# A change to a kernel

A Trainium2 kernel in Tile for eight cores. Each change is traced through the code before it is run; then its result is given, and at the end why.

## The inputs

From the reference program:

~~~python
D_MODEL = 1024
BATCH = 1
SEQ = 1024
DEPTH = 1
N_META = 16
MIX_WIDTH = D_MODEL
MIX_A = MIX_WIDTH // 2
MIX_B = MIX_WIDTH - MIX_A
N_POOL_GROUPS = 4
POOL_GROUP_DIM = MIX_A // N_POOL_GROUPS
POOL_WINDOWS = (2, 4, 8, 16)
N_CONV_HEADS = 8
CONV_WIDTH = 3
MIX_IN = MIX_A + 3 * MIX_B
N_PEER_HEADS = 8
N_KEYS = 128
N_EXPERTS = N_KEYS * N_KEYS
D_QUERY = 256
D_QUERY_HALF = D_QUERY // 2
PEER_TOPK = 16
TOKEN_BLOCK = 128
EPS = 1e-6
kernel_name = "hymba_pool_shortconv_peer_layer"
_drawn_inputs = setup_float32
def setup_float32(seed: int = 0) -> dict:
    key = jax.random.key(0)
    ks = jax.random.split(key, 16)
    f32 = jnp.float32
    nrm = lambda k, shape, scale: jax.random.normal(k, shape, f32) * scale
    gain = lambda k, shape: 1.0 + 0.02 * jax.random.normal(k, shape, f32)
    return {
        "x": jax.random.normal(ks[0], (BATCH, SEQ, D_MODEL), f32),
        "meta_tokens": nrm(ks[1], (N_META, D_MODEL), 1.0),
        "norm_mix_g": gain(ks[2], (DEPTH, D_MODEL)),
        "w_in": nrm(ks[3], (DEPTH, D_MODEL, MIX_IN), D_MODEL ** -0.5),
        "pool_w": nrm(ks[4], (DEPTH, N_POOL_GROUPS, POOL_GROUP_DIM, POOL_GROUP_DIM), POOL_GROUP_DIM ** -0.5),
        "pool_scale": 1.0 + 0.1 * jax.random.normal(ks[5], (DEPTH, MIX_A), f32),
        "conv_w": nrm(ks[6], (DEPTH, CONV_WIDTH, MIX_B), CONV_WIDTH ** -0.5),
        "norm_a_g": gain(ks[7], (DEPTH, MIX_A)),
        "norm_b_g": gain(ks[8], (DEPTH, MIX_B)),
        "w_out": nrm(ks[9], (DEPTH, MIX_WIDTH, D_MODEL), MIX_WIDTH ** -0.5),
        "norm_ffn_g": gain(ks[10], (DEPTH, D_MODEL)),
        "w_query": nrm(ks[11], (DEPTH, D_MODEL, N_PEER_HEADS * D_QUERY), D_MODEL ** -0.5),
        "sub_keys": nrm(ks[12], (DEPTH, N_PEER_HEADS, 2, N_KEYS, D_QUERY_HALF), D_QUERY_HALF ** -0.5),
        "expert_u": nrm(ks[13], (DEPTH, N_EXPERTS, D_MODEL), D_MODEL ** -0.5),
        "expert_v": nrm(ks[14], (DEPTH, N_EXPERTS, D_MODEL), 0.5),
        "norm_final_g": gain(ks[15], (D_MODEL,)),
    }
def setup_float32(seed=0):
    import zlib
    import numpy as np
    out = dict(_drawn_inputs(seed))
    spreads = {}
    factors = {'meta_tokens': 2.734,
     'norm_a_g': 30.076,
     'norm_b_g': 31.472,
     'norm_final_g': 23.553,
     'norm_ffn_g': 16.868}
    for name, (base, spread) in spreads.items():
        noise = np.random.default_rng([zlib.crc32(name.encode()), seed]).standard_normal(out[name].shape)
        drawn = base * np.exp(spread * noise) if base else spread * noise
        out[name] = __import__('jax').numpy.asarray(drawn.astype(out[name].dtype))
    for name, factor in factors.items():
        out[name] = (out[name] * factor).astype(out[name].dtype)
    return out
def setup_inputs():
    return {k: jnp.asarray(v).astype(jnp.bfloat16) for k, v in setup_float32(0).items()}
~~~

## The kernel

This version passes the check below. Parts that the changes do not touch are left out, as marked.

~~~python
from concourse import mybir
import concourse.bass as bass
from concourse.masks import make_identity
AF = mybir.ActivationFunctionType
OP = mybir.AluOpType
BF = mybir.dt.bfloat16
F32 = mybir.dt.float32
I32 = mybir.dt.int32
U32 = mybir.dt.uint32
GROUPS = [list(range(8))]
FGROUPS = [(0, 1, 2, 3), (4, 5), (6,), (7,)]
EPS = 1e-6
G0 = 17
def input_shard_spec():
    a = ("core_a", "core_b", "hbm")
    return {"expert_u": (None, a, None), "expert_v": (None, a, None)}
def kernel(tc, ins, outs):
    nc = tc.nc
    out = outs[0]
    with tc.sbuf_pool(name="cst", bufs=1) as cst, \
         tc.sbuf_pool(name="big", bufs=1) as big, \
         tc.psum_pool(name="ps", bufs=2) as psp:
        def acc_tile(shape, name):
            return psp.tile(shape, F32, name=name, tag="acc", bufs=4)
        def tr_tile(shape, name, dt=BF):
            return psp.tile(shape, dt, name=name, tag="tr", bufs=2)
        def g_tile(shape, name, dt=F32):
            return psp.tile(shape, dt, name=name, tag="gg", bufs=2)
        ENG = mybir.EngineType
        chc = cst.tile([128, 32], F32, name="chc")
        gfc = cst.tile([128, 16], F32, name="gfc")
        xfT = cst.tile([128, 2, 8, 64], BF, name="xfT")
        gT = cst.tile([128, 3, 128], BF, name="gT")
        skT = cst.tile([128, 16, 128], BF, name="skT")
        ident = cst.tile([128, 128], BF, name="ident")
        identf = cst.tile([128, 128], F32, name="identf")
        onesb = cst.tile([128, 128], BF, name="onesb")
        mhalf = cst.tile([128, 1], F32, name="mhalf")
        epsc = cst.tile([128, 1], F32, name="epsc")
        warm = cst.tile([128, 1], F32, name="warm")
        iotaC = cst.tile([128, 128, 8], BF, name="iotaC")
        Z = cst.tile([128, 112], BF, name="Z")
        xT = big.tile([128, 2, 8, 512], BF, name="xT", tag="xT")
        uv = ins["expert_u"][0].rearrange("(a p) d -> p a d", p=128)
        UN = {}
        UT = {}
        def load_u(a2):
            UN[a2] = cst.tile([128, 2, 1024], BF, name="un%d" % a2, tag="un", bufs=4)
            nc.sync.dma_start(out=UN[a2][:], in_=uv[:, 2 * a2:2 * a2 + 2, :])
        def load_ut(a2, engs):
            for i in range(2):
                a = 2 * a2 + i
                pu = tr_tile([128, 8, 128], "pu")
                for k in range(8):
                    nc.tensor.transpose(pu[:, k, :], UN[a2][:, i, k * 128:(k + 1) * 128], ident[:])
                ut = big.tile([128, 8, 128], BF, name="ut%d" % a, tag="ut", bufs=16)
                if engs[i] == "v":
                    nc.vector.tensor_copy(out=ut[:], in_=pu[:])
                else:
                    nc.scalar.copy(out=ut[:], in_=pu[:])
                UT[a] = ut
        with tc.sbuf_pool(name="fr", bufs=1, reuse_waits="tile") as fr:
            win = big.tile([128, 8, 2048], BF, name="win", tag="b1")
            wiv = ins["w_in"][0].rearrange("(k p) n -> p k n", p=128)
            CH = [0, 1, 4, 6, 5, 7, 2, 3]
            def load_win(q):
                nc.sync.dma_start(out=win[:, :, q * 256:(q + 1) * 256], in_=wiv[:, :, q * 256:(q + 1) * 256])
            rows = fr.tile([32, 128], BF, name="rows")
            rows2 = fr.tile([8, 128], BF, name="rows2")
            hm = fr.tile([32, 1024], BF, name="hm")
            pidu = fr.tile([32, 1], U32, name="pidu")
# ... lines 72 to 76 left out
            xo = fr.tile([128, 1024], BF, name="xo")
# ... lines 78 to 81 left out
            poolw = fr.tile([128, 4, 128], BF, name="poolw")
# ... lines 83 to 85 left out
            wout = big.tile([128, 8, 1024], BF, name="wout", tag="b3")
# ... lines 87 to 91 left out
            skn = cst.tile([128, 16, 128], BF, name="skn", tag="un", bufs=4)
# ... lines 93 to 95 left out
            with tc.manual_schedule(engines={ENG.PE, ENG.DVE, ENG.Activation, ENG.Pool}):
# ... lines 97 to 100 left out
                ri = fr.tile([32, 1], I32, name="ri")
# ... lines 102 to 108 left out
                pf = fr.tile([32, 4], F32, name="pf")
                sel = fr.tile([32, 16], BF, name="sel")
                fold = fr.tile([32, 16], BF, name="fold")
# ... lines 112 to 118 left out
                sqx = fr.tile([128, 8, 144], BF, name="sqx")
                xgT = fr.tile([128, 8, 144], BF, name="xgT")
                xrT = fr.tile([128, 8, 128], BF, name="xrT")
# ... lines 122 to 135 left out
                def xg(b):
                    nc.vector.tensor_tensor(out=xgT[:, 4 * b:4 * b + 4, 16:144], in0=pts[b][:], in1=gmb[:, 4 * b:4 * b + 4, :].to_broadcast([128, 4, 128]), op=OP.mult)
                def xs(b):
                    nc.scalar.activation(out=sqx[:, 4 * b:4 * b + 4, 16:144], in_=pts[b][:], func=AF.Square)
# ... lines 140 to 145 left out
                PJ = {}
                def proj(q):
                    ps = acc_tile([128, 2, 144], "pj%d" % q)
                    for i in range(2):
                        ct = 2 * q + i
                        for k in range(8):
                            nc.tensor.matmul(ps[:, i, :], lhsT=win[:, k, ct * 128:(ct + 1) * 128], rhs=xgT[:, k, :], start=(k == 0), stop=(k == 7))
                    PJ[q] = ps
# ... lines 154 to 156 left out
                rt = fr.tile([128, 144], F32, name="rt")
                rB = fr.tile([128, 144], F32, name="rB")
                rB2 = fr.tile([128, 144], F32, name="rB2")
# ... lines 160 to 164 left out
                f2 = big.tile([128, 8192], F32, name="f2", tag="b2")
                acopy = f2[:, 0:576].rearrange("p (g t) -> p g t", g=4)
                ccopy = f2[:, 576:1152].rearrange("p (g t) -> p g t", g=4)
                u = f2[:, 1152:1728].rearrange("p (g t) -> p g t", g=4)
                hT = f2[:, 2048:3072].rearrange("p (k t) -> p k t", k=8)
                hg = f2[:, 3072:4096].rearrange("p (k t) -> p k t", k=8)
                ybn = f2[:, 4096:4608].rearrange("p (k t) -> p k t", k=4)
                cv = fr.tile([128, 4, 128], F32, name="cv")
                yb = fr.tile([128, 4, 128], F32, name="yb")
                pooled = fr.tile([128, 4, 128], BF, name="pooled")
                yT = fr.tile([128, 8, 128], BF, name="yT")
                sq = fr.tile([128, 8, 128], BF, name="sq")
                sd = fr.tile([128, 2, 128], F32, name="sd")
                rn = fr.tile([128, 2, 128], F32, name="rn")
                PN = {}
                r2 = rB[:].unsqueeze(1).to_broadcast([128, 2, 144])
                r22 = rB2[:].unsqueeze(1).to_broadcast([128, 2, 144])
                CUR = {}
                def a_in(q):
                    nc.vector.tensor_tensor(out=acopy[:, 2 * q:2 * q + 2, :], in0=PJ[q][:], in1=r2, op=OP.mult)
                def a_win(g, eng):
                    cur = acopy[:, g, :]
                    for lv in range(g + 1):
                        sh = 1 << lv
                        lo = 2 * sh - 1
                        nx = fr.tile([128, 144], F32, name="pl", tag="pl%d" % (g == 3), bufs=2)
                        eng.tensor_tensor(out=nx[:, lo:144], in0=cur[:, lo:144], in1=cur[:, lo - sh:144 - sh], op=OP.add)
                        cur = nx
                    CUR[g] = cur
                def a_out(g):
                    nc.vector.scalar_tensor_tensor(out=pooled[:, g, :], in0=CUR[g][:, 16:144], scalar=1.0 / (2 << g), in1=acopy[:, g, 16:144], op0=OP.mult, op1=OP.subtract)
                def a_mix(g):
                    nc.tensor.matmul(py[:, g, :], lhsT=poolw[:, g, :], rhs=pooled[:, g, :], start=True, stop=True)
                def a_sq(g):
                    nc.scalar.activation(out=sq[:, g, :], in_=py[:, g, :], func=AF.Square, scale=chc[:, g:g + 1])
                def c_in(i):
                    nc.vector.tensor_tensor(out=ccopy[:, 2 * i:2 * i + 2, :], in0=PJ[4 + i][:], in1=r22, op=OP.mult)
                def v_in(i):
                    nc.vector.tensor_tensor(out=u[:, 2 * i:2 * i + 2, :], in0=PJ[6 + i][:], in1=ccopy[:, 2 * i:2 * i + 2, :], op=OP.mult)
                    for g in (2 * i, 2 * i + 1):
                        nc.scalar.activation(out=cv[:, g, :], in_=u[:, g, 14:142], func=AF.Copy, scale=chc[:, 12 + g:13 + g])
                def taps(i):
                    for tap in (1, 2):
                        for g in (2 * i, 2 * i + 1):
                            nc.vector.scalar_tensor_tensor(out=cv[:, g, :], in0=u[:, g, 14 + tap:142 + tap], scalar=chc[:, 12 + 4 * tap + g:13 + 4 * tap + g], in1=cv[:, g, :], op0=OP.mult, op1=OP.add)
                    nc.gpsimd.tensor_tensor(out=cv[:, 2 * i:2 * i + 2, :], in0=cv[:, 2 * i:2 * i + 2, :], in1=rB[:, 16:144].unsqueeze(1).to_broadcast([128, 2, 128]), op=OP.mult)
                def b_in(i):
                    sl = slice(2 * i, 2 * i + 2)
                    nc.vector.tensor_tensor(out=yb[:, sl, :], in0=PJ[2 + i][:, :, 16:144], in1=cv[:, sl, :], op=OP.mult)
                    nc.scalar.activation(out=sq[:, 4 + 2 * i:6 + 2 * i, :], in_=yb[:, sl, :], func=AF.Square)
                    nc.gpsimd.tensor_tensor(out=ybn[:, sl, :], in0=yb[:, sl, :], in1=chc[:, 8 + 2 * i:10 + 2 * i].unsqueeze(2).to_broadcast([128, 2, 128]), op=OP.mult)
                def nrm_mm(br, ks):
                    if br not in PN:
                        PN[br] = tr_tile([128, 128], "pn%d" % br, F32)
                    for k in ks:
                        nc.tensor.matmul(PN[br][:], lhsT=onesb[:], rhs=sq[:, 4 * br + k, :], start=(k == 0), stop=(k == 3))
                def nrm(br):
                    nc.scalar.activation(out=sd[:, br, :], in_=PN[br][:], func=AF.Sqrt, scale=1.0 / 512.0, bias=epsc[:])
                proj(0)
# ... lines 224 to 232 left out
                py = g_tile([128, 4, 128], "py")
# ... lines 234 to 254 left out
                nc.vector.reciprocal(out=rn[:, 0, :], in_=sd[:, 0, :])
                proj(5)
                c_in(1)
                for g in range(4):
                    nc.vector.scalar_tensor_tensor(out=yT[:, g, :], in0=py[:, g, :], scalar=gfc[:, 8 + g:9 + g], in1=rn[:, 0, :], op0=OP.mult, op1=OP.mult)
                proj(7)
                v_in(1)
                taps(1)
                proj(2)
                b_in(0)
                proj(3)
                nrm_mm(1, (0, 1))
                b_in(1)
                po = [acc_tile([128, 2, 128], "po%d" % q) for q in range(4)]
                def out_mm(q, br):
                    for i in range(2):
                        dt = 2 * q + i
                        for k in range(4 * br, 4 * br + 4):
                            nc.tensor.matmul(po[q][:, i, :], lhsT=wout[:, k, dt * 128:(dt + 1) * 128], rhs=yT[:, k, :], start=(br == 0 and k == 0 and i == 0), stop=(k == 7 and i == 1))
                out_mm(0, 0)
                nrm_mm(1, (2, 3))
                nrm(1)
                nc.vector.reciprocal(out=rn[:, 1, :], in_=sd[:, 1, :])
                nc.vector.tensor_tensor(out=yT[:, 4:8, :], in0=ybn, in1=rn[:, 1, :].unsqueeze(1).to_broadcast([128, 4, 128]), op=OP.mult)
                out_mm(1, 0)
                out_mm(2, 0)
                sqh = fr.tile([128, 8, 128], BF, name="sqh")
                pnf = tr_tile([128, 128], "pnf", F32)
                for q in range(4):
                    if q == 3:
                        out_mm(3, 0)
                    out_mm(q, 1)
                    sl = slice(2 * q, 2 * q + 2)
                    nc.vector.tensor_tensor(out=hT[:, sl, :], in0=po[q][:], in1=xrT[:, sl, :], op=OP.add)
                    nc.scalar.activation(out=sqh[:, sl, :], in_=hT[:, sl, :], func=AF.Square)
                    nc.gpsimd.tensor_tensor(out=hg[:, sl, :], in0=hT[:, sl, :], in1=chc[:, 24 + 2 * q:26 + 2 * q].unsqueeze(2).to_broadcast([128, 2, 128]), op=OP.mult)
                    if q > 0:
                        for i in range(2):
                            nc.tensor.matmul(pnf[:], lhsT=onesb[:], rhs=sqh[:, 2 * q - 2 + i, :], start=(q == 1 and i == 0), stop=False)
                for i in range(2):
                    nc.tensor.matmul(pnf[:], lhsT=onesb[:], rhs=sqh[:, 6 + i, :], start=False, stop=(i == 1))
                sdf = fr.tile([128, 128], F32, name="sdf")
                rF = fr.tile([128, 128], F32, name="rF")
                nc.scalar.activation(out=sdf[:], in_=pnf[:], func=AF.Sqrt, scale=1.0 / 1024.0, bias=epsc[:])
                for hf in range(2):
                    ts = slice(64 * hf, 64 * hf + 64)
                    nc.vector.reciprocal(out=rF[:, ts], in_=sdf[:, ts])
                    nc.vector.tensor_tensor(out=xfT[:, hf], in0=hg[:, :, ts], in1=rF[:, ts].unsqueeze(1).to_broadcast([128, 8, 64]), op=OP.mult)
                nc.scalar.activation(out=warm[:], in_=sdf[:, 0:1], func=AF.Gelu)
                with tc.collective(replica_groups=GROUPS, shared_outs=[xT[:]], sems=2, stream="ag") as cc:
                    for hf in range(2):
                        cc.remote_dma_broadcast_einops(xT[:, hf], xfT[:, hf].rearrange("p k t -> p (k t)"), remote_sem=cc.sems[hf], repeat="R p f -> S p R f")
                        cc.wait_inc(cc.sems[hf], 16, acquire=[xT[:, hf]])
                load_ut(0, "va")
                load_ut(1, "va")
                h = cst.tile([128, 1024], F32, name="h")
                for hf in range(2):
                    pth = acc_tile([128, 4, 128], "pth%d" % hf)
                    for k in range(4):
                        nc.tensor.transpose(pth[:, k, :], hT[:, 4 * hf + k, :], identf[:])
                    nc.vector.tensor_copy(out=h[:, 512 * hf:512 * hf + 512], in_=pth[:].rearrange("p k t -> p (k t)"))
                for b in range(2):
# ... lines 317 to 321 left out
                    if b == 0:
                        nc.scalar.copy(out=sv, in_=pv_)
                    else:
                        nc.vector.tensor_copy(out=sv, in_=pv_)
                load_ut(2, "va")
                zi = cst.tile([128, 112], F32, name="zi")
                zp = cst.tile([128, 1], I32, name="zp")
                zpf = cst.tile([128, 1], F32, name="zpf")
                nc.gpsimd.iota(iotaC[:], pattern=[[1, 128], [0, 8]], base=0, channel_multiplier=0, allow_small_or_imprecise_dtypes=True)
                nc.gpsimd.iota(zi[:], pattern=[[1, 112]], base=-48, channel_multiplier=0, allow_small_or_imprecise_dtypes=True)
                nc.gpsimd.iota(zp[:], pattern=[[0, 1]], base=0, channel_multiplier=1)
                nc.vector.tensor_scalar(out=zp[:], in0=zp[:], scalar1=15, scalar2=None, op0=OP.bitwise_and)
                nc.vector.tensor_copy(out=zpf[:], in_=zp[:])
                nc.vector.tensor_scalar(out=Z[:], in0=zi[:], scalar1=zpf[:], scalar2=None, op0=OP.is_equal)
                msel = {}
                for n in (16, 32):
                    m = cst.tile([64, 64], F32, name="msel%d" % n)
                    nc.vector.tensor_copy(out=m[:], in_=identf[0:64, 0:64])
                    for s_ in range(n, 64, n):
                        for c0 in range(0, 64, n):
                            s0 = (c0 + s_) % 64
                            nc.vector.tensor_tensor(out=m[:, c0:c0 + n], in0=m[:, c0:c0 + n], in1=identf[0:64, s0:s0 + n], op=OP.add)
                    msel[n] = m
                wq = big.tile([128, 8, 2048], BF, name="wq", tag="b2")
                nc.gpsimd.tensor_copy(out=wq[:, 0, ::256], in_=xT[:, 0, 0, 0:8])
        wqv = ins["w_query"][0].rearrange("(k p) n -> p k n", p=128)
        for q in range(8):
            nc.sync.dma_start(out=wq[:, :, q * 256:(q + 1) * 256], in_=wqv[:, :, q * 256:(q + 1) * 256])
        for a2 in range(3, 8):
            load_u(a2)
        gfin = []
        hq = []
        for fi, fg in enumerate(FGROUPS):
            n = 16 * len(fg)
            cf = 64 // n
            w = 1024 // cf
            gt = cst.tile([64, w], BF, name="gfin%d" % fi)
            ht = cst.tile([64, w], F32, name="hq%d" % fi)
            for c in range(cf):
                nc.sync.dma_start(out=gt[c * n:(c + 1) * n, :], in_=ins["norm_final_g"][c * w:(c + 1) * w].partition_broadcast(n))
                nc.sync.dma_start(out=ht[c * n:(c + 1) * n, :], in_=h[16 * fg[0]:16 * fg[0] + n, c * w:(c + 1) * w])
            gfin.append(gt)
            hq.append(ht)
        act = big.tile([128, 16, 1024], BF, name="act", tag="b1")
        precv = big.tile([128, 8, 1024], BF, name="precv", tag="b3")
        yalls = [nc.dram_tensor("yall%d" % fi, [8, 64, 16 * len(fg) * 16], BF) for fi, fg in enumerate(FGROUPS)]
        units = []
        for a2 in range(8):
            units += [(2 * a2, 0), (2 * a2 + 1, 0), (2 * a2, 1), (2 * a2 + 1, 1)]
        def hidden(ui):
            a, hf = units[ui]
            ph = acc_tile([128, 8, 64], "ph")
            for k in range(8):
                nc.tensor.matmul(ph[:], lhsT=UT[a][:, k, :], rhs=xT[:, hf, :, k * 64:(k + 1) * 64], start=(k == 0), stop=(k == 7))
            av = act[:, a, 512 * hf:512 * hf + 512].rearrange("p (j r t) -> p r j t", j=4, r=8)
            nc.scalar.activation(out=av, in_=ph[:].rearrange("p r (j t) -> p r j t", j=4), func=AF.Gelu)
            if ui % 4 == 2 and 2 < ui // 4 + 2 < 8:
                load_ut(ui // 4 + 2, "aa")
        with tc.manual_schedule(engines={mybir.EngineType.PE}):
            for ui in range(3):
                hidden(ui)
            with tc.sbuf_pool(name="md", bufs=1, reuse_waits="tile") as md:
                qT = md.tile([128, 16, 128], BF, name="qT")
                s = md.tile([128, 16, 128], F32, name="s")
                def query(b):
                    pq = g_tile([128, 4, 128], "pq")
                    for i in range(4):
                        ct = 4 * b + i
                        for k in range(8):
                            nc.tensor.matmul(pq[:, i, :].rearrange("p (a t) -> p a t", a=2), lhsT=wq[:, k, ct * 128:(ct + 1) * 128], rhs=xfT[:, :, k, :], start=(k == 0), stop=(k == 7))
                    nc.scalar.copy(out=qT[:, 4 * b:4 * b + 4, :], in_=pq[:])
                def scores(b):
                    p_s = g_tile([128, 4, 128], "p_s")
                    for i in range(4):
                        ct = 4 * b + i
                        nc.tensor.matmul(p_s[:, i, :], lhsT=qT[:, ct, :], rhs=skT[:, ct, :], start=True, stop=True)
                    nc.scalar.copy(out=s[:, 4 * b:4 * b + 4, :], in_=p_s[:])
# ... lines 399 to 405 left out
                m16 = md.tile([128, 8, 2, 16], F32, name="m16")
                ix = md.tile([128, 8, 2, 16], U32, name="ix")
                ixb = md.tile([128, 8, 2, 16], BF, name="ixb")
                for hd in range(8):
                    for p in range(2):
                        sv = s[:, 2 * hd + p, :]
                        s2 = md.tile([128, 128], F32, name="s2", bufs=2)
# ... lines 413 to 418 left out
                code = md.tile([128, 8, 50], I32, name="code")
                C = md.tile([128, 8, 50], F32, name="C")
# ... lines 421 to 433 left out
                t16 = md.tile([128, 8, 16], F32, name="t16")
                for hd in range(8):
                    c2 = md.tile([128, 50], F32, name="c2", bufs=2)
# ... lines 437 to 439 left out
                d16 = md.tile([128, 8, 16], F32, name="d16")
                nc.vector.tensor_tensor(out=d16[:], in0=t16[:], in1=t16[:, :, 0:1].to_broadcast([128, 8, 16]), op=OP.subtract)
                e16 = md.tile([128, 8, 16], F32, name="e16")
                nc.scalar.activation(out=e16[:], in_=d16[:], func=AF.Exp)
                z8 = md.tile([128, 8], F32, name="z8")
                nc.vector.tensor_reduce(out=z8[:], in_=e16[:], axis=mybir.AxisListType.X, op=OP.add)
                nc.vector.reciprocal(out=z8[:], in_=z8[:])
                gib = md.tile([128, 3, 8, 16], BF, name="gib")
                nc.vector.tensor_tensor(out=gib[:, 2], in0=e16[:], in1=z8[:].unsqueeze(2).to_broadcast([128, 8, 16]), op=OP.mult)
                ab = md.tile([128, 2, 8, 16], I32, name="ab")
# ... lines 450 to 452 left out
                abb = md.tile([128, 2, 8, 16], BF, name="abb")
                nc.vector.tensor_copy(out=abb[:], in_=ab[:])
                iotaA = md.tile([128, 16, 16], BF, name="iotaA")
                nc.gpsimd.iota(iotaA[:], pattern=[[1, 16], [0, 16]], base=0, channel_multiplier=0, allow_small_or_imprecise_dtypes=True)
                for p in range(2):
                    eq = md.tile([128, 8, 16, 16], BF, name="eq", bufs=1)
# ... lines 459 to 469 left out
        with tc.sbuf_pool(name="lt", bufs=1, reuse_waits="tile") as lt:
            grecv = big.tile([128, 8, 8, 256], BF, name="grecv", tag="b2")
            VT = []
            with tc.collective(replica_groups=GROUPS, shared_outs=[grecv[:], precv[:]] + [y_[:, :, :] for y_ in yalls], sems=20, stream="gp") as cc, \
                 tc.manual_schedule(engines={mybir.EngineType.PE}):
                state = {}
                def g_sub(j, sub):
                    if sub == 0:
                        state["Gs"] = lt.tile([128, 128, 16], BF, name="Gs", bufs=2)
                    Gs = state["Gs"]
                    t0 = 16 * j + 8 * sub
                    A = lt.tile([128, 128, 8], BF, name="A", bufs=2)
                    B = lt.tile([128, 128, 8], BF, name="B", bufs=2)
                    Ag = lt.tile([128, 128, 8], BF, name="Ag", bufs=2)
                    bc = lambda i: gT[:, i, t0:t0 + 8].unsqueeze(1).to_broadcast([128, 128, 8])
                    nc.vector.tensor_tensor(out=A[:], in0=iotaC[:], in1=bc(0), op=OP.is_equal)
                    nc.gpsimd.tensor_tensor(out=Ag[:], in0=A[:], in1=bc(2), op=OP.mult)
                    g_send()
                    nc.vector.tensor_tensor(out=B[:], in0=iotaC[:], in1=bc(1), op=OP.is_equal)
                    for tq in range(2):
                        pg = g_tile([128, 4, 128], "pg")
                        for t in range(4):
                            nc.tensor.matmul(pg[:, t, :], lhsT=B[:, :, 4 * tq + t], rhs=Ag[:, :, 4 * tq + t], start=True, stop=True)
                        c = 8 * sub + 4 * tq
                        nc.scalar.copy(out=Gs[:, :, c:c + 4].rearrange("p i t -> p t i"), in_=pg[:])
                    if sub == 1:
                        state["send"] = (j, Gs)
                def g_send():
                    if "send" in state:
                        j, Gs = state.pop("send")
                        cc.remote_dma_broadcast_einops(grecv[:, j], Gs[:].rearrange("p (s a) t -> p s (a t)", s=8), remote_sem=cc.sems[j], rearrange="R p S f -> S p R f")
                        cc.wait_inc(cc.sems[j], 16, acquire=[grecv[:, j]])
                def g_next():
                    if gq:
                        g_sub(*gq.pop(0))
                    else:
                        g_send()
                gq = [(j, sub) for j in range(8) for sub in range(2)]
                for ui in range(G0, 32):
                    hidden(ui)
                    g_next()
                vvw = ins["expert_v"][0].rearrange("(a p) d -> p a d", p=128)
                for a in range(16):
                    vt = big.tile([128, 1024], BF, name="vt%d" % a, tag="ut", bufs=16)
                    nc.sync.dma_start(out=vt[:], in_=vvw[:, a, :])
                    VT.append(vt)
                FS = {}
                def final_sum(fi):
                    fg = FGROUPS[fi]
                    n = 16 * len(fg)
                    cf = 64 // n
                    w = 1024 // cf
                    o = lt.tile([64, w], F32, name="o%d" % fi)
                    y = lt.tile([64, w], BF, name="y%d" % fi)
                    nh = (w + 511) // 512
                    sso = cst.tile([64, 2], F32, name="sso%d" % fi)
                    for hf in range(nh):
                        wn = w // nh
                        sl = slice(hf * wn, (hf + 1) * wn)
                        pf_ = tr_tile([64, wn], "pfin", F32)
                        ops = [(jj, j, c) for jj, j in enumerate(fg) for c in range(cf)]
                        for oi, (jj, j, c) in enumerate(ops):
                            off = c * n + 16 * jj
                            nc.tensor.matmul(pf_[:], lhsT=Z[:, 48 - off:112 - off], rhs=precv[:, j, c * w + hf * wn:c * w + (hf + 1) * wn], start=(oi == 0), stop=(oi == len(ops) - 1))
                        nc.vector.tensor_tensor(out=o[:, sl], in0=pf_[:], in1=hq[fi][:, sl], op=OP.add)
                        nc.scalar.activation(out=y[:, sl], in_=o[:, sl], func=AF.Square, accum_out=sso[:, hf:hf + 1])
                    if nh == 2:
                        nc.vector.tensor_tensor(out=sso[:, 0:1], in0=sso[:, 0:1], in1=sso[:, 1:2], op=OP.add)
                    FS[fi] = (o, y, sso, n, cf, w)
                def final_out(fi):
                    o, y, sso, n, cf, w = FS[fi]
                    fg = FGROUPS[fi]
                    src = sso[:, 0:1]
                    if cf > 1:
                        pm = tr_tile([64, 1], "pm", F32)
                        nc.tensor.matmul(pm[:], lhsT=msel[n][:], rhs=sso[:, 0:1], start=True, stop=True)
                        src = pm[:]
                    t = cst.tile([64, 1], F32, name="rt%d" % fi)
                    nc.vector.tensor_scalar(out=t[:], in0=src, scalar1=1.0 / 1024.0, scalar2=EPS, op0=OP.mult, op1=OP.add)
                    ro = cst.tile([64, 1], F32, name="ro%d" % fi)
                    nc.gpsimd.tensor_tensor(out=ro[:], in0=t[:], in1=mhalf[0:64, :], op=OP.pow)
                    nc.vector.scalar_tensor_tensor(out=y[:], in0=o[:, 0:w], scalar=ro[:], in1=gfin[fi][:], op0=OP.mult, op1=OP.mult)
                    yall = yalls[fi]
                    cc.remote_dma_broadcast_einops(yall[:, :, :], y[:], remote_sem=cc.sems[16 + fi], repeat="R p f -> S R p f")
                    cc.wait_inc(cc.sems[16 + fi], 16, acquire=[yall[:, :, :]])
                    r0 = 16 * fg[0]
                    for c in range(cf):
                        nc.sync.dma_start(out=out[0].rearrange("(r q) d -> r q d", r=8)[:, r0:r0 + n, c * w:(c + 1) * w], in_=yall[:, c * n:(c + 1) * n, :])
                inside = {5: 0, 6: 1, 7: 2}
                for j in range(8):
                    for ah in range(2):
                        av = act[:, 8 * ah:8 * ah + 8, j * 128:(j + 1) * 128].rearrange("p a (r t) -> p a r t", r=8)
                        gv = grecv[:, j].rearrange("p r (a t) -> p a r t", t=16)[:, 8 * ah:8 * ah + 8]
                        nc.vector.tensor_tensor(out=av, in0=av, in1=gv, op=OP.mult)
                    pv = [acc_tile([128, 512], "pv%d" % i) for i in range(2)]
                    for a in range(16):
# ... lines 566 to 569 left out
                        if a == 6 and j in inside:
                            final_sum(inside[j])
                        if a == 11 and j in inside:
                            final_out(inside[j])
                    pS = lt.tile([128, 1024], BF, name="pS", bufs=2)
                    nc.vector.tensor_copy(out=pS[:, 0:512], in_=pv[0][:])
                    nc.scalar.copy(out=pS[:, 512:1024], in_=pv[1][:])
                    cc.remote_dma_broadcast_einops(precv[:, j], pS[:], remote_sem=cc.sems[8 + j], rearrange="R (S p) f -> S (R p) f")
                    cc.wait_inc(cc.sems[8 + j], 16, acquire=[precv[:, j]])
                final_sum(3)
                final_out(3)
~~~

## The check

Each version is built for the chip and then run in the instruction-level simulator with its race detector on. The run must end, and the outputs must be finite and agree with the reference within bounds. A version can fail by a data race, a semaphore race, a deadlock, NaN or inf, wrong values, a read of memory that it has not written, or a refusal by the build. The simulator fills memory that was never written with NaN and refuses most reads of bytes that still belong to an earlier tile. Tile gives a tile its slot at its first write; tiles of one tag take their slots in the order in which the code first writes them, while other ready work may be reordered; a deadlock over slots is found when the kernel is built.

## Change 1, to the kernel above

~~~diff
--- before.py
+++ after.py
@@ -10,7 +10,7 @@
 GROUPS = [list(range(8))]
 FGROUPS = [(0, 1, 2, 3), (4, 5), (6,), (7,)]
 EPS = 1e-6
-G0 = 17
+G0 = 13
 def input_shard_spec():
     a = ("core_a", "core_b", "hbm")
     return {"expert_u": (None, a, None), "expert_v": (None, a, None)}
@@ -39,7 +39,8 @@
         epsc = cst.tile([128, 1], F32, name="epsc")
         warm = cst.tile([128, 1], F32, name="warm")
         iotaC = cst.tile([128, 128, 8], BF, name="iotaC")
-        Z = cst.tile([128, 112], BF, name="Z")
+        Z = cst.tile([128, 3, 128], BF, name="Z")
+        ZI = {1: 0, 2: 1, 4: 2}
         xT = big.tile([128, 2, 8, 512], BF, name="xT", tag="xT")
         uv = ins["expert_u"][0].rearrange("(a p) d -> p a d", p=128)
         UN = {}
@@ -168,7 +169,6 @@
                 u = f2[:, 1152:1728].rearrange("p (g t) -> p g t", g=4)
                 hT = f2[:, 2048:3072].rearrange("p (k t) -> p k t", k=8)
                 hg = f2[:, 3072:4096].rearrange("p (k t) -> p k t", k=8)
-                ybn = f2[:, 4096:4608].rearrange("p (k t) -> p k t", k=4)
                 cv = fr.tile([128, 4, 128], F32, name="cv")
                 yb = fr.tile([128, 4, 128], F32, name="yb")
                 pooled = fr.tile([128, 4, 128], BF, name="pooled")
@@ -207,12 +207,12 @@
                     for tap in (1, 2):
                         for g in (2 * i, 2 * i + 1):
                             nc.vector.scalar_tensor_tensor(out=cv[:, g, :], in0=u[:, g, 14 + tap:142 + tap], scalar=chc[:, 12 + 4 * tap + g:13 + 4 * tap + g], in1=cv[:, g, :], op0=OP.mult, op1=OP.add)
-                    nc.gpsimd.tensor_tensor(out=cv[:, 2 * i:2 * i + 2, :], in0=cv[:, 2 * i:2 * i + 2, :], in1=rB[:, 16:144].unsqueeze(1).to_broadcast([128, 2, 128]), op=OP.mult)
+                    (nc.gpsimd, nc.vector)[i].tensor_tensor(out=cv[:, 2 * i:2 * i + 2, :], in0=cv[:, 2 * i:2 * i + 2, :], in1=rB[:, 16:144].unsqueeze(1).to_broadcast([128, 2, 128]), op=OP.mult)
                 def b_in(i):
                     sl = slice(2 * i, 2 * i + 2)
                     nc.vector.tensor_tensor(out=yb[:, sl, :], in0=PJ[2 + i][:, :, 16:144], in1=cv[:, sl, :], op=OP.mult)
                     nc.scalar.activation(out=sq[:, 4 + 2 * i:6 + 2 * i, :], in_=yb[:, sl, :], func=AF.Square)
-                    nc.gpsimd.tensor_tensor(out=ybn[:, sl, :], in0=yb[:, sl, :], in1=chc[:, 8 + 2 * i:10 + 2 * i].unsqueeze(2).to_broadcast([128, 2, 128]), op=OP.mult)
+                    nc.gpsimd.tensor_tensor(out=yT[:, 4 + 2 * i:6 + 2 * i, :], in0=yb[:, sl, :], in1=chc[:, 8 + 2 * i:10 + 2 * i].unsqueeze(2).to_broadcast([128, 2, 128]), op=OP.mult)
                 def nrm_mm(br, ks):
                     if br not in PN:
                         PN[br] = tr_tile([128, 128], "pn%d" % br, F32)
@@ -252,61 +252,86 @@
                 taps(0)
                 nrm_mm(0, range(4))
                 nrm(0)
-                nc.vector.reciprocal(out=rn[:, 0, :], in_=sd[:, 0, :])
                 proj(5)
                 c_in(1)
-                for g in range(4):
+                nc.vector.reciprocal(out=rn[:, 0, :], in_=sd[:, 0, :])
+                def a_fin(g):
                     nc.vector.scalar_tensor_tensor(out=yT[:, g, :], in0=py[:, g, :], scalar=gfc[:, 8 + g:9 + g], in1=rn[:, 0, :], op0=OP.mult, op1=OP.mult)
                 proj(7)
                 v_in(1)
+                a_fin(0)
                 taps(1)
                 proj(2)
                 b_in(0)
+                a_fin(1)
+                a_fin(2)
+                a_fin(3)
                 proj(3)
+                hA = f2[:, 5120:6144].rearrange("p (k t) -> p k t", k=8)
+                po = {}
+                def out_mm(q, br):
+                    if (q // 2, br) not in po:
+                        po[(q // 2, br)] = acc_tile([128, 4, 128], "po%d%d" % (q // 2, br))
+                    for i in range(2):
+                        dt = 2 * q + i
+                        for k in range(4):
+                            nc.tensor.matmul(po[(q // 2, br)][:, dt % 4, :], lhsT=wout[:, 4 * br + k, dt * 128:(dt + 1) * 128], rhs=yT[:, 4 * br + k, :], start=(k == 0), stop=(k == 3))
+                sqh = fr.tile([128, 8, 128], BF, name="sqh")
+                pnf = g_tile([128, 128], "pnf")
+                rb4 = rn[:, 1, :].unsqueeze(1).to_broadcast([128, 2, 128])
+                def h_a(q):
+                    sl = slice(2 * q, 2 * q + 2)
+                    ps_ = slice(2 * (q % 2), 2 * (q % 2) + 2)
+                    nc.vector.tensor_tensor(out=hA[:, sl, :], in0=po[(q // 2, 0)][:, ps_, :], in1=xrT[:, sl, :], op=OP.add)
+                def h_b(q):
+                    sl = slice(2 * q, 2 * q + 2)
+                    ps_ = slice(2 * (q % 2), 2 * (q % 2) + 2)
+                    nc.vector.tensor_tensor(out=hT[:, sl, :], in0=po[(q // 2, 1)][:, ps_, :], in1=rb4, op=OP.mult)
+                    nc.vector.tensor_tensor(out=hT[:, sl, :], in0=hT[:, sl, :], in1=hA[:, sl, :], op=OP.add)
+                    nc.scalar.activation(out=sqh[:, sl, :], in_=hT[:, sl, :], func=AF.Square)
+                    nc.gpsimd.tensor_tensor(out=hg[:, sl, :], in0=hT[:, sl, :], in1=chc[:, 24 + 2 * q:26 + 2 * q].unsqueeze(2).to_broadcast([128, 2, 128]), op=OP.mult)
+                def h_n(q):
+                    for i in range(2):
+                        nc.tensor.matmul(pnf[:], lhsT=onesb[:], rhs=sqh[:, 2 * q + i, :], start=(q == 0 and i == 0), stop=(q == 3 and i == 1))
+                out_mm(0, 0)
                 nrm_mm(1, (0, 1))
                 b_in(1)
-                po = [acc_tile([128, 2, 128], "po%d" % q) for q in range(4)]
-                def out_mm(q, br):
-                    for i in range(2):
-                        dt = 2 * q + i
-                        for k in range(4 * br, 4 * br + 4):
-                            nc.tensor.matmul(po[q][:, i, :], lhsT=wout[:, k, dt * 128:(dt + 1) * 128], rhs=yT[:, k, :], start=(br == 0 and k == 0 and i == 0), stop=(k == 7 and i == 1))
-                out_mm(0, 0)
+                out_mm(1, 0)
                 nrm_mm(1, (2, 3))
                 nrm(1)
+                h_a(0)
                 nc.vector.reciprocal(out=rn[:, 1, :], in_=sd[:, 1, :])
-                nc.vector.tensor_tensor(out=yT[:, 4:8, :], in0=ybn, in1=rn[:, 1, :].unsqueeze(1).to_broadcast([128, 4, 128]), op=OP.mult)
-                out_mm(1, 0)
+                out_mm(0, 1)
+                out_mm(1, 1)
                 out_mm(2, 0)
-                sqh = fr.tile([128, 8, 128], BF, name="sqh")
-                pnf = tr_tile([128, 128], "pnf", F32)
-                for q in range(4):
-                    if q == 3:
-                        out_mm(3, 0)
-                    out_mm(q, 1)
-                    sl = slice(2 * q, 2 * q + 2)
-                    nc.vector.tensor_tensor(out=hT[:, sl, :], in0=po[q][:], in1=xrT[:, sl, :], op=OP.add)
-                    nc.scalar.activation(out=sqh[:, sl, :], in_=hT[:, sl, :], func=AF.Square)
-                    nc.gpsimd.tensor_tensor(out=hg[:, sl, :], in0=hT[:, sl, :], in1=chc[:, 24 + 2 * q:26 + 2 * q].unsqueeze(2).to_broadcast([128, 2, 128]), op=OP.mult)
-                    if q > 0:
-                        for i in range(2):
-                            nc.tensor.matmul(pnf[:], lhsT=onesb[:], rhs=sqh[:, 2 * q - 2 + i, :], start=(q == 1 and i == 0), stop=False)
-                for i in range(2):
-                    nc.tensor.matmul(pnf[:], lhsT=onesb[:], rhs=sqh[:, 6 + i, :], start=False, stop=(i == 1))
+                h_b(0)
+                h_a(1)
+                h_b(1)
+                h_a(2)
+                out_mm(2, 1)
+                h_n(0)
+                h_b(2)
+                h_n(1)
+                out_mm(3, 0)
+                h_a(3)
+                out_mm(3, 1)
+                h_b(3)
+                h_n(2)
+                h_n(3)
                 sdf = fr.tile([128, 128], F32, name="sdf")
                 rF = fr.tile([128, 128], F32, name="rF")
                 nc.scalar.activation(out=sdf[:], in_=pnf[:], func=AF.Sqrt, scale=1.0 / 1024.0, bias=epsc[:])
+                load_ut(0, "aa")
                 for hf in range(2):
                     ts = slice(64 * hf, 64 * hf + 64)
                     nc.vector.reciprocal(out=rF[:, ts], in_=sdf[:, ts])
                     nc.vector.tensor_tensor(out=xfT[:, hf], in0=hg[:, :, ts], in1=rF[:, ts].unsqueeze(1).to_broadcast([128, 8, 64]), op=OP.mult)
-                nc.scalar.activation(out=warm[:], in_=sdf[:, 0:1], func=AF.Gelu)
                 with tc.collective(replica_groups=GROUPS, shared_outs=[xT[:]], sems=2, stream="ag") as cc:
                     for hf in range(2):
                         cc.remote_dma_broadcast_einops(xT[:, hf], xfT[:, hf].rearrange("p k t -> p (k t)"), remote_sem=cc.sems[hf], repeat="R p f -> S p R f")
                         cc.wait_inc(cc.sems[hf], 16, acquire=[xT[:, hf]])
-                load_ut(0, "va")
-                load_ut(1, "va")
+                load_ut(1, "av")
+                nc.scalar.activation(out=warm[:], in_=sdf[:, 0:1], func=AF.Gelu)
                 h = cst.tile([128, 1024], F32, name="h")
                 for hf in range(2):
                     pth = acc_tile([128, 4, 128], "pth%d" % hf)
@@ -323,45 +348,58 @@
                         nc.scalar.copy(out=sv, in_=pv_)
                     else:
                         nc.vector.tensor_copy(out=sv, in_=pv_)
-                load_ut(2, "va")
-                zi = cst.tile([128, 112], F32, name="zi")
+                zi = cst.tile([128, 128], F32, name="zi")
                 zp = cst.tile([128, 1], I32, name="zp")
-                zpf = cst.tile([128, 1], F32, name="zpf")
+                zpf = cst.tile([128, 3], F32, name="zpf")
                 nc.gpsimd.iota(iotaC[:], pattern=[[1, 128], [0, 8]], base=0, channel_multiplier=0, allow_small_or_imprecise_dtypes=True)
-                nc.gpsimd.iota(zi[:], pattern=[[1, 112]], base=-48, channel_multiplier=0, allow_small_or_imprecise_dtypes=True)
+                nc.gpsimd.iota(zi[:], pattern=[[1, 128]], base=-64, channel_multiplier=0, allow_small_or_imprecise_dtypes=True)
                 nc.gpsimd.iota(zp[:], pattern=[[0, 1]], base=0, channel_multiplier=1)
                 nc.vector.tensor_scalar(out=zp[:], in0=zp[:], scalar1=15, scalar2=None, op0=OP.bitwise_and)
-                nc.vector.tensor_copy(out=zpf[:], in_=zp[:])
-                nc.vector.tensor_scalar(out=Z[:], in0=zi[:], scalar1=zpf[:], scalar2=None, op0=OP.is_equal)
+                nc.vector.tensor_copy(out=zpf[:, 0:1], in_=zp[:])
+                for cf, i in ZI.items():
+                    if i > 0:
+                        nc.vector.tensor_scalar(out=zpf[:, i:i + 1], in0=zpf[:, 0:1], scalar1=float(cf), scalar2=None, op0=OP.mult)
+                    nc.vector.tensor_scalar(out=Z[:, i, :], in0=zi[:], scalar1=zpf[:, i:i + 1], scalar2=None, op0=OP.is_equal)
                 msel = {}
                 for n in (16, 32):
+                    cf = 64 // n
                     m = cst.tile([64, 64], F32, name="msel%d" % n)
-                    nc.vector.tensor_copy(out=m[:], in_=identf[0:64, 0:64])
-                    for s_ in range(n, 64, n):
-                        for c0 in range(0, 64, n):
-                            s0 = (c0 + s_) % 64
-                            nc.vector.tensor_tensor(out=m[:, c0:c0 + n], in0=m[:, c0:c0 + n], in1=identf[0:64, s0:s0 + n], op=OP.add)
+                    iv = identf[0:64, 0:64].rearrange("k (t c) -> k t c", c=cf)
+                    mv = m[:].rearrange("k (t c) -> k t c", c=cf)
+                    nc.vector.tensor_copy(out=mv, in_=iv[:, :, 0:1].to_broadcast([64, n, cf]))
+                    for c in range(1, cf):
+                        nc.vector.tensor_tensor(out=mv, in0=mv, in1=iv[:, :, c:c + 1].to_broadcast([64, n, cf]), op=OP.add)
                     msel[n] = m
                 wq = big.tile([128, 8, 2048], BF, name="wq", tag="b2")
                 nc.gpsimd.tensor_copy(out=wq[:, 0, ::256], in_=xT[:, 0, 0, 0:8])
         wqv = ins["w_query"][0].rearrange("(k p) n -> p k n", p=128)
-        for q in range(8):
-            nc.sync.dma_start(out=wq[:, :, q * 256:(q + 1) * 256], in_=wqv[:, :, q * 256:(q + 1) * 256])
-        for a2 in range(3, 8):
-            load_u(a2)
         gfin = []
         hq = []
-        for fi, fg in enumerate(FGROUPS):
-            n = 16 * len(fg)
-            cf = 64 // n
-            w = 1024 // cf
-            gt = cst.tile([64, w], BF, name="gfin%d" % fi)
-            ht = cst.tile([64, w], F32, name="hq%d" % fi)
-            for c in range(cf):
-                nc.sync.dma_start(out=gt[c * n:(c + 1) * n, :], in_=ins["norm_final_g"][c * w:(c + 1) * w].partition_broadcast(n))
-                nc.sync.dma_start(out=ht[c * n:(c + 1) * n, :], in_=h[16 * fg[0]:16 * fg[0] + n, c * w:(c + 1) * w])
-            gfin.append(gt)
-            hq.append(ht)
+        with tc.manual_schedule(engines={ENG.SP}):
+            for q in range(8):
+                nc.sync.dma_start(out=wq[:, :, q * 256:(q + 1) * 256], in_=wqv[:, :, q * 256:(q + 1) * 256])
+            for a2 in range(3, 7):
+                load_u(a2)
+            for fi, fg in enumerate(FGROUPS):
+                n = 16 * len(fg)
+                cf = 64 // n
+                w = 1024 // cf
+                gt = cst.tile([64, w], BF, name="gfin%d" % fi)
+                ht = cst.tile([64, w], F32, name="hq%d" % fi)
+                for c in range(cf):
+                    nc.sync.dma_start(out=gt[c:64:cf, :], in_=ins["norm_final_g"][c * w:(c + 1) * w].partition_broadcast(n))
+                    nc.sync.dma_start(out=ht[c:64:cf, :], in_=h[16 * fg[0]:16 * fg[0] + n, c * w:(c + 1) * w])
+                gfin.append(gt)
+                hq.append(ht)
+            load_u(7)
+        hqs = []
+        for part in range(2):
+            t = cst.tile([64, 256], BF, name="hqs%d" % part)
+            if part == 0:
+                nc.gpsimd.tensor_copy(out=t[:], in_=hq[3][:])
+            else:
+                nc.gpsimd.tensor_tensor(out=t[:], in0=hq[3][:], in1=hqs[0][:], op=OP.subtract)
+            hqs.append(t)
         act = big.tile([128, 16, 1024], BF, name="act", tag="b1")
         precv = big.tile([128, 8, 1024], BF, name="precv", tag="b3")
         yalls = [nc.dram_tensor("yall%d" % fi, [8, 64, 16 * len(fg) * 16], BF) for fi, fg in enumerate(FGROUPS)]
@@ -375,7 +413,7 @@
                 nc.tensor.matmul(ph[:], lhsT=UT[a][:, k, :], rhs=xT[:, hf, :, k * 64:(k + 1) * 64], start=(k == 0), stop=(k == 7))
             av = act[:, a, 512 * hf:512 * hf + 512].rearrange("p (j r t) -> p r j t", j=4, r=8)
             nc.scalar.activation(out=av, in_=ph[:].rearrange("p r (j t) -> p r j t", j=4), func=AF.Gelu)
-            if ui % 4 == 2 and 2 < ui // 4 + 2 < 8:
+            if ui % 4 == 1 and ui // 4 + 2 < 8:
                 load_ut(ui // 4 + 2, "aa")
         with tc.manual_schedule(engines={mybir.EngineType.PE}):
             for ui in range(3):
@@ -475,12 +513,12 @@
                 state = {}
                 def g_sub(j, sub):
                     if sub == 0:
-                        state["Gs"] = lt.tile([128, 128, 16], BF, name="Gs", bufs=2)
+                        state["Gs"] = lt.tile([128, 128, 16], BF, name="Gs", bufs=3)
                     Gs = state["Gs"]
                     t0 = 16 * j + 8 * sub
-                    A = lt.tile([128, 128, 8], BF, name="A", bufs=2)
-                    B = lt.tile([128, 128, 8], BF, name="B", bufs=2)
-                    Ag = lt.tile([128, 128, 8], BF, name="Ag", bufs=2)
+                    A = lt.tile([128, 128, 8], BF, name="A", bufs=3)
+                    B = lt.tile([128, 128, 8], BF, name="B", bufs=3)
+                    Ag = lt.tile([128, 128, 8], BF, name="Ag", bufs=3)
                     bc = lambda i: gT[:, i, t0:t0 + 8].unsqueeze(1).to_broadcast([128, 128, 8])
                     nc.vector.tensor_tensor(out=A[:], in0=iotaC[:], in1=bc(0), op=OP.is_equal)
                     nc.gpsimd.tensor_tensor(out=Ag[:], in0=A[:], in1=bc(2), op=OP.mult)
@@ -507,7 +545,12 @@
                 gq = [(j, sub) for j in range(8) for sub in range(2)]
                 for ui in range(G0, 32):
                     hidden(ui)
-                    g_next()
+                    if ui >= G0 + 1:
+                        g_next()
+                xl = big.tile([128, 4096], F32, name="xl", tag="xT")
+                pSv = xl[:, 2048:3072].bitcast(BF).rearrange("p (b f) -> p b f", b=2)
+                yv = xl[:, 3072:4096].bitcast(BF)
+                FO = [0, 1024, 1536, 1792]
                 vvw = ins["expert_v"][0].rearrange("(a p) d -> p a d", p=128)
                 for a in range(16):
                     vt = big.tile([128, 1024], BF, name="vt%d" % a, tag="ut", bufs=16)
@@ -519,19 +562,25 @@
                     n = 16 * len(fg)
                     cf = 64 // n
                     w = 1024 // cf
-                    o = lt.tile([64, w], F32, name="o%d" % fi)
-                    y = lt.tile([64, w], BF, name="y%d" % fi)
+                    o = xl[0:64, FO[fi]:FO[fi] + w]
+                    y = yv[0:64, FO[fi]:FO[fi] + w]
                     nh = (w + 511) // 512
                     sso = cst.tile([64, 2], F32, name="sso%d" % fi)
                     for hf in range(nh):
                         wn = w // nh
                         sl = slice(hf * wn, (hf + 1) * wn)
                         pf_ = tr_tile([64, wn], "pfin", F32)
+                        if fi == 3:
+                            for part in range(2):
+                                nc.tensor.matmul(pf_[:], lhsT=ident[0:64, 0:64], rhs=hqs[part][:], start=(part == 0), stop=False)
                         ops = [(jj, j, c) for jj, j in enumerate(fg) for c in range(cf)]
                         for oi, (jj, j, c) in enumerate(ops):
-                            off = c * n + 16 * jj
-                            nc.tensor.matmul(pf_[:], lhsT=Z[:, 48 - off:112 - off], rhs=precv[:, j, c * w + hf * wn:c * w + (hf + 1) * wn], start=(oi == 0), stop=(oi == len(ops) - 1))
-                        nc.vector.tensor_tensor(out=o[:, sl], in0=pf_[:], in1=hq[fi][:, sl], op=OP.add)
+                            off = c + 16 * jj * cf
+                            nc.tensor.matmul(pf_[:], lhsT=Z[:, ZI[cf], 64 - off:128 - off], rhs=precv[:, j, c * w + hf * wn:c * w + (hf + 1) * wn], start=(oi == 0 and fi != 3), stop=(oi == len(ops) - 1))
+                        if fi == 3:
+                            o = pf_[:]
+                        else:
+                            nc.vector.tensor_tensor(out=o[:, sl], in0=pf_[:], in1=hq[fi][:, sl], op=OP.add)
                         nc.scalar.activation(out=y[:, sl], in_=o[:, sl], func=AF.Square, accum_out=sso[:, hf:hf + 1])
                     if nh == 2:
                         nc.vector.tensor_tensor(out=sso[:, 0:1], in0=sso[:, 0:1], in1=sso[:, 1:2], op=OP.add)
@@ -548,13 +597,12 @@
                     nc.vector.tensor_scalar(out=t[:], in0=src, scalar1=1.0 / 1024.0, scalar2=EPS, op0=OP.mult, op1=OP.add)
                     ro = cst.tile([64, 1], F32, name="ro%d" % fi)
                     nc.gpsimd.tensor_tensor(out=ro[:], in0=t[:], in1=mhalf[0:64, :], op=OP.pow)
-                    nc.vector.scalar_tensor_tensor(out=y[:], in0=o[:, 0:w], scalar=ro[:], in1=gfin[fi][:], op0=OP.mult, op1=OP.mult)
+                    nc.vector.scalar_tensor_tensor(out=y, in0=o[:, 0:w], scalar=ro[:], in1=gfin[fi][:], op0=OP.mult, op1=OP.mult)
                     yall = yalls[fi]
-                    cc.remote_dma_broadcast_einops(yall[:, :, :], y[:], remote_sem=cc.sems[16 + fi], repeat="R p f -> S R p f")
+                    cc.remote_dma_broadcast_einops(yall[:, :, :], y, remote_sem=cc.sems[16 + fi], repeat="R p f -> S R p f")
                     cc.wait_inc(cc.sems[16 + fi], 16, acquire=[yall[:, :, :]])
                     r0 = 16 * fg[0]
-                    for c in range(cf):
-                        nc.sync.dma_start(out=out[0].rearrange("(r q) d -> r q d", r=8)[:, r0:r0 + n, c * w:(c + 1) * w], in_=yall[:, c * n:(c + 1) * n, :])
+                    nc.sync.dma_start(out=out[0].rearrange("(r q) d -> r q d", r=8)[:, r0:r0 + n, :], in_=yall[:, :, :].rearrange("r (t c) f -> r t (c f)", c=cf))
                 inside = {5: 0, 6: 1, 7: 2}
                 for j in range(8):
                     for ah in range(2):
@@ -571,10 +619,10 @@
                             final_sum(inside[j])
                         if a == 11 and j in inside:
                             final_out(inside[j])
-                    pS = lt.tile([128, 1024], BF, name="pS", bufs=2)
+                    pS = pSv[:, j % 2, :]
                     nc.vector.tensor_copy(out=pS[:, 0:512], in_=pv[0][:])
                     nc.scalar.copy(out=pS[:, 512:1024], in_=pv[1][:])
-                    cc.remote_dma_broadcast_einops(precv[:, j], pS[:], remote_sem=cc.sems[8 + j], rearrange="R (S p) f -> S (R p) f")
+                    cc.remote_dma_broadcast_einops(precv[:, j], pS, remote_sem=cc.sems[8 + j], rearrange="R (S p) f -> S (R p) f")
                     cc.wait_inc(cc.sems[8 + j], 16, acquire=[precv[:, j]])
                 final_sum(3)
                 final_out(3)
~~~

### Trace

1. Hunks in order.
- `G0` 17 to 13. `Z` becomes [128,3,128], with `ZI`.
- `ybn` is dropped from f2. The second `taps` multiply moves to DVE, and `b_in` writes yT[4:8] in bf16 on Pool.
- `a_fin` is spread out. `po` becomes four one-bank tiles (tag acc), `hA` is f2[5120:6144], and `pnf` moves from tag tr to gg.
- `load_ut(0)` and `load_ut(1)` get other places or copy engines, and `load_ut(2)` moves into `hidden(1)`.
- Z, zpf and msel are rebuilt. SP loads get a manual order with strided partitions. `hqs` is new.
- `lt` buffers go from 2 to 3, and `g_next` starts one unit later.
- `xl` (tag xT) replaces o, y and pS. `final_sum(3)` stays in PSUM, and there is one output DMA per group.

2. Branch b algebra. Before, ybn*rn went through wout; now wout is applied to yb*gain, and `h_b` multiplies by `rb4`. rn[:,1,:] varies only with token t, and the contraction runs over channels, so the factor comes out. hA = po(br 0)+xrT, then hT = po(br 1)*rn + hA. The bf16 rounding falls on the unnormalised value, with the same relative size. The result is equal.

3. Acc slots. The last projections are 5, 7, 2, 3. The po tiles are first written in the order 00, 01, 10, 11, so they take the slots of PJ5 (read by `c_in(1)`), PJ7 (`v_in(1)`), PJ2 (`b_in(0)`) and PJ3 (`b_in(1)`). `out_mm(0,0)` is the first write and `c_in(1)` precedes it. `out_mm(2,1)` stands after `b_in(1)`. Each po is 4*128*4 = 2048 B, exactly one bank. No slot cycle.

4. Is a partial sum destroyed by the `start` of a neighbour in the same bank? `start=(k == 0), stop=(k == 3)` finishes each 128-column slice before the next starts. The Trainium skill says in its PSUM page that `first_mm` clears bits over the bank, not data, so finished slices keep their values. No group is open across another in a po bank. PN[1] and pnf, which do stay open, lie in other banks.

5. Bank conflicts: `out_mm(3,0)` writes po10[2:4] after `h_a(2)` read po10[0:2]. Both touch one tile and one bank, and Tile orders such pairs between engines. `h_a(0)` likewise waits for `out_mm(1,0)`, which PE issued earlier. Ordered.

6. Can the manual order lock up? PE: out_mm(0,1), (1,1), (2,0), (2,1), h_n(0), h_n(1), (3,0), (3,1), h_n(2), h_n(3). DVE: h_a0, rn, h_b0, h_a1, h_b1, h_a2, h_b2, h_a3, h_b3. h_n(1) needs sqh from h_b(1), which needs only out_mm(1,1) and h_a(1). out_mm(3,0) waits for h_a(2), which needs out_mm(2,0). Every wait points backwards in trace order. pnf takes a gg slot; the last printed reader of py is `a_fin(3)`, earlier still. load_ut(0)'s pu tiles take tr slots released by nrm(0) and nrm(1).

7. f2: hT 2048:3072, hg 3072:4096, hA 5120:6144 of 8192. No printed view overlaps hA.

8. Slots of tag "un" (4): un0, un1, skn, un2, then un3..un7. SP order: wq, load_u(3..6), gfin/hq, load_u(7). One of load_u(3..6) needs un2 freed by load_ut(2), now in `hidden(1)`. Does that wait on something behind it on SP? `hidden(0)` and `hidden(1)` need xT, UT[0], UT[1] and acc tiles; nothing from hq or wq. Units 3 to 6 fall in left-out lines, between queries by the look of it; those need wq, which heads the SP list. The hq loads precede load_u(7), so hqs on Pool gets its data without load_ut(3). No cycle.

9. UT timing: ui=1 loads a2=2 (used at ui=8), ui=5 loads 3 (used at 12), ui=13 loads 5 (at 20), ui=21 loads 7 (at 28). ui=25 gives 8 and stops. All are ahead of use.

10. G stream. Calls run over ui=14..31, that is 18. gq holds 16; ui=29 issues g_sub(7,1), ui=30 takes the else branch and sends j=7, ui=31 does nothing. Before, 15 calls were printed, so a remaining call must be in left-out lines; with gq empty it does nothing. Every grecv[:, j] is sent once and precedes its read in the j loop.

11. Z: zi[c] = c-64 and zpf[:,i] = cf*(p&15). Column m of `Z[:, ZI[cf], 64 - off:128 - off]` is one where m = off + cf*(p&15) = cf*(16jj + p&15) + c. Ends: cf=1 off=48 gives slice 16:80; cf=2 off=33 reaches m=63; cf=4 off=3 reaches 63. This matches `gt[c:64:cf]`, `ht[c:64:cf]` (16 rows at cf=4) and `"r (t c) f -> r t (c f)"`, whose c stride w merges into 1024. msel: m[k,t,*] sums identf[k,t*cf+c] over c, which is one where k//cf == t. Layouts agree.

12. Is the partition step of 2 or 4 legal? The one-row rule binds compute engines; these are DMAs stepping dim 0, which is where the DGE takes the partition. Compute reads whole [64,w] tiles. Legal by that reading.

13. xl: 16384 B, equal to xT. The last reader of xT is `hidden(31)`, and xl's first writes are the copies after pv(0), later. Both xT remote arrivals were waited for with `acquire` before hidden read them. Regions in F32 words: o 0:2048 (FO 0, 1024, 1536, 1792, the last unused), pSv 2048:3072, yv 3072:4096. Disjoint, and written before read.

14. Does pS at j=2 overwrite the source of the j=0 send? Both name pSv[:,0,:] of one tile. Formerly a slot release waited for the send; now the write-after-read goes through Tile's access history, which records the remote DMA's read of the same bytes. The wait survives in that form; the riskiest access, closed by the operand `pS` in `remote_dma_broadcast_einops`.

15. `final_sum(3)`: two identity matmuls start the group (part==0), then Z matmuls with start False and the last with stop. hqs hi plus lo keeps about 16 bits. `o = pf_[:]` stays in one tr slot, pm takes the other. The final multiply has one PSUM input, o; gfin and ro are SBUF.

16. lt: Gs 3*4096 + 9*2048 = 30720 B, formerly 20480 + 8192 + 4096 + 4096 = 36864. cst grows by 544 + 64 + 8 + 1024, about 1.6 KiB, so the last phase shrinks. fr and md rise by that amount. Printed: big 131072, cst about 45.9 KB and fr about 30.7 KB, roughly 5 KB under about 212,800.

17. Weighing: algebra, layouts, slots and orders all close. Riskiest is the sub-tile reuse in xl, closed by tracked accesses on one tile; behind it come strided-partition loads and the fr space. A pass is forecast.

Verdict before the run: it passes the check (chance of passing: 77 in 100).

### Result

The version passed the check.

## Why change 1 passed

A near version read memory that it had not written, or went out of bounds:

~~~text
concourse.bass_interp.WorkerFailure: Worker process crashed during simulation: 1 (exit code 1), 2 (exit code 1), 3 (exit code 1), 4 (exit code 1), 5 (exit code 1), 6 (exit code 1), 7 (exit code 1), 8 (exit code 1)
Worker 1 raised ValueError: gfin1_693: access pattern [[1024, 32], [1, 1024]] at element offset 0, with 2-byte elements, spans bytes [0, 2048) of each partition, counted from the tensor's first byte there, but the tensor's bytes there are [0, 1024). On trn2 a run past the end does not wrap into the next partition: it lands on whatever is allocated after the tensor in the same one. Keep the access inside the tensor, or allocate one tensor that covers the whole range
[cut]
~~~

From that version to this one:

~~~diff
--- before.py
+++ after.py
@@ -387,6 +387,7 @@
                 gt = cst.tile([64, w], BF, name="gfin%d" % fi)
                 ht = cst.tile([64, w], F32, name="hq%d" % fi)
-                nc.sync.dma_start(out=gt[:].rearrange("(t c) f -> t c f", c=cf), in_=ins["norm_final_g"][:].partition_broadcast(n).rearrange("t (c f) -> t c f", c=cf))
-                nc.sync.dma_start(out=ht[:].rearrange("(t c) f -> t c f", c=cf), in_=h[16 * fg[0]:16 * fg[0] + n, :].rearrange("t (c f) -> t c f", c=cf))
+                for c in range(cf):
+                    nc.sync.dma_start(out=gt[c:64:cf, :], in_=ins["norm_final_g"][c * w:(c + 1) * w].partition_broadcast(n))
+                    nc.sync.dma_start(out=ht[c:64:cf, :], in_=h[16 * fg[0]:16 * fg[0] + n, c * w:(c + 1) * w])
                 gfin.append(gt)
                 hq.append(ht)
~~~

The place that could most easily have broken is the interleaved row layout of `gt` and `ht`, where row t*cf + c holds column block c of token t. The near version wrote it as `gt[:].rearrange("(t c) f -> t c f", c=cf)`, which makes c a later dimension that steps whole partitions.

For gfin1, cf is 2 and w is 512, so a partition of the tile holds 512 × 2 = 1024 bytes. The message shows `[[1024, 32], [1, 1024]]`: dim 0 steps two rows, and c merges with f into a run of 1024 elements, 2048 bytes. It says such a run does not wrap into the next partition, and gives this as trn2 behaviour.

The skill's DMA page states the same rule: the partition comes from dim 0 only, later steps stay inside that partition's row, and the data lands in unrelated bytes. That is the deciding rule.

The passing lines loop over c and write `gt[c:64:cf, :]` and `ht[c:64:cf, :]`, so dim 0 carries the partition step and each run is w elements, exactly one row. Z, msel and the `"r (t c) f -> r t (c f)"` store use the same t*cf + c order. The run stopped at gfin1; the same rearrange of `ht` was not run alone.

The trace in hindsight. The forecast was right. Step 12 decided it, by asking whether the partition step sits in dim 0.

False in step 12: "Compute reads whole [64,w] tiles". `hq[fi][:, sl]` reads hq[0] in two 512-column halves of 1024; all 64 partitions are read, so the conclusion stands.

False in step 10: "a remaining call must be in left-out lines". 16 subs and a last send need 17 calls, 15 were printed, so two were missing.

False in step 6: "which needs only out_mm(1,1) and h_a(1)". `h_b` also multiplies by `rb4`, so it needs the reciprocal that writes rn[:,1,:]; that stands earlier on DVE, so the conclusion stands.

Steps 8 and 10 rest partly on left-out lines, and step 14 on an assumed tracking of the remote read. Under the checker the result settles step 16's space total and the reuse of pSv. The other recounted numbers hold.

To carry over. When a DMA load is given an interleaved partition layout, check that the partition step of its SBUF side is in dim 0 and that each later run fits one row of the tile.
